# Reordered start-up, first gate/up chunk and mixer-to-FFN2 hand-over in a macaron transformer block

A Trainium2 kernel in Tile, reviewed for correctness before it was run.

## The reference

~~~python
import jax, jax.numpy as jnp
from jax import lax
import numpy as np
D_MODEL = 1024
BATCH = 1
SEQ = 512
DEPTH = 1
POOL_WINDOWS = (2, 4, 8, 16)
POOL_WIDTH = D_MODEL // 2
POOL_GROUP = POOL_WIDTH // len(POOL_WINDOWS)
HEAD_DIM = 64
N_HEADS = (D_MODEL // 2) // HEAD_DIM
N_KV_HEADS = 2
ATTN_WIDTH = N_HEADS * HEAD_DIM
KV_WIDTH = N_KV_HEADS * HEAD_DIM
WINDOW = 128
BLOCK = 128
ROPE_THETA = 500000.0
ROT_DIM = HEAD_DIM // 4
MIX_WIDTH = POOL_WIDTH + ATTN_WIDTH
IN_WIDTH = POOL_WIDTH + ATTN_WIDTH + 2 * KV_WIDTH
D_FF = 2816
EPS = 1e-6
NEG_INF = -1e30
kernel_name = "hybrid_pool_swa_macaron_block"
def rms_norm(x, g):
    xf = x.astype(jnp.float32)
    y = xf * lax.rsqrt(jnp.mean(xf * xf, axis=-1, keepdims=True) + EPS)
    return (y * g.astype(jnp.float32)).astype(x.dtype)
def swiglu(h, w_gu, w_down):
    gate, up = jnp.split(h @ w_gu, 2, axis=-1)
    return (jax.nn.silu(gate) * up) @ w_down
def pool_mix(u, w_pool, pool_scale):
    B, S, C = u.shape
    uf = u.astype(jnp.float32)
    cs = jnp.concatenate([jnp.zeros((B, 1, C), jnp.float32), jnp.cumsum(uf, axis=1)], axis=1)
    t = jnp.arange(S)
    outs = []
    for g, w in enumerate(POOL_WINDOWS):
        lo, hi = g * POOL_GROUP, (g + 1) * POOL_GROUP
        start = jnp.maximum(t + 1 - w, 0)
        cnt = (t + 1 - start).astype(jnp.float32)
        csg = cs[:, :, lo:hi]
        mean = (csg[:, 1:] - csg[:, start]) / cnt[None, :, None]
        outs.append(mean - uf[:, :, lo:hi])
    d = jnp.stack(outs, axis=2).astype(u.dtype)
    y = jnp.einsum('bsgc,gcd->bsgd', d, w_pool).reshape(B, S, POOL_WIDTH)
    return y * pool_scale
def apply_partial_rope(x, cos, sin):
    half = ROT_DIM // 2
    x1, x2 = x[..., :half], x[..., half:ROT_DIM]
    rot = jnp.concatenate([x1 * cos - x2 * sin, x2 * cos + x1 * sin], axis=-1)
    return jnp.concatenate([rot, x[..., ROT_DIM:]], axis=-1)
def swa_with_sinks(q, k, v, sinks):
    B, S = q.shape[0], q.shape[1]
    nb = S // BLOCK
    G = N_HEADS // N_KV_HEADS
    qb = q.reshape(B, nb, BLOCK, N_KV_HEADS, G, HEAD_DIM)
    pad = ((0, 0), (BLOCK, 0), (0, 0), (0, 0))
    kp = jnp.pad(k, pad).reshape(B, nb + 1, BLOCK, N_KV_HEADS, HEAD_DIM)
    vp = jnp.pad(v, pad).reshape(B, nb + 1, BLOCK, N_KV_HEADS, HEAD_DIM)
    kb = jnp.concatenate([kp[:, :-1], kp[:, 1:]], axis=2)
    vb = jnp.concatenate([vp[:, :-1], vp[:, 1:]], axis=2)
    s = jnp.einsum('bnqkgd,bnjkd->bnkgqj', qb, kb,
                   preferred_element_type=jnp.float32) * (HEAD_DIM ** -0.5)
    qi = jnp.arange(BLOCK)[:, None]
    kj = jnp.arange(2 * BLOCK)[None, :]
    diff = qi + BLOCK - kj
    band = (diff >= 0) & (diff < WINDOW)
    key_abs = jnp.arange(nb)[:, None] * BLOCK - BLOCK + kj
    valid = band[None] & (key_abs >= 0)[:, None, :]
    s = jnp.where(valid[None, :, None, None], s, NEG_INF)
    sink = jnp.broadcast_to(sinks.astype(jnp.float32).reshape(1, 1, N_KV_HEADS, G, 1, 1),
                            s.shape[:-1] + (1,))
    p = jax.nn.softmax(jnp.concatenate([s, sink], axis=-1), axis=-1)[..., :-1]
    o = jnp.einsum('bnkgqj,bnjkd->bnqkgd', p.astype(v.dtype), vb)
    return o.reshape(B, S, ATTN_WIDTH)
def token_mixer(h, cos, sin, w_in, w_pool, pool_scale, sinks, g_pool, g_attn, w_out):
    B, S, _ = h.shape
    z = h @ w_in
    u = z[..., :POOL_WIDTH]
    q = z[..., POOL_WIDTH:MIX_WIDTH].reshape(B, S, N_HEADS, HEAD_DIM)
    k = z[..., MIX_WIDTH:MIX_WIDTH + KV_WIDTH].reshape(B, S, N_KV_HEADS, HEAD_DIM)
    v = z[..., MIX_WIDTH + KV_WIDTH:].reshape(B, S, N_KV_HEADS, HEAD_DIM)
    pool_out = pool_mix(u, w_pool, pool_scale)
    q = apply_partial_rope(q, cos, sin)
    k = apply_partial_rope(k, cos, sin)
    attn_out = swa_with_sinks(q, k, v, sinks)
    y = jnp.concatenate([rms_norm(pool_out, g_pool), rms_norm(attn_out, g_attn)], axis=-1)
    return y @ w_out
def setup_inputs(seed: int = 0) -> dict:
    key = jax.random.key(seed)
    ks = jax.random.split(key, 24)
    f32 = jnp.float32
    def w(k, shape, fan_in):
        return jax.random.normal(k, shape, f32) * fan_in ** -0.5
    def gain(k, n):
        return 1.0 + 0.05 * jax.random.normal(k, (DEPTH, n), f32)
    x = jax.random.normal(ks[0], (BATCH, SEQ, D_MODEL), f32)
    offset = jax.random.randint(ks[1], (BATCH, 1), 0, 4096, jnp.int32)
    positions = offset + jnp.arange(SEQ, dtype=jnp.int32)[None, :]
    return {
        "x": x,
        "positions": positions,
        "ffn1_pre": gain(ks[2], D_MODEL),
        "ffn1_w_gu": w(ks[3], (DEPTH, D_MODEL, 2 * D_FF), D_MODEL),
        "ffn1_w_down": w(ks[4], (DEPTH, D_FF, D_MODEL), D_FF),
        "ffn1_post": gain(ks[5], D_MODEL),
        "mix_pre": gain(ks[6], D_MODEL),
        "w_in": w(ks[7], (DEPTH, D_MODEL, IN_WIDTH), D_MODEL),
        "w_pool": w(ks[8], (DEPTH, len(POOL_WINDOWS), POOL_GROUP, POOL_GROUP), POOL_GROUP),
        "pool_scale": 0.5 + 0.05 * jax.random.normal(ks[9], (DEPTH, POOL_WIDTH), f32),
        "sinks": 0.5 * jax.random.normal(ks[10], (DEPTH, N_HEADS), f32),
        "g_pool": gain(ks[11], POOL_WIDTH),
        "g_attn": gain(ks[12], ATTN_WIDTH),
        "w_out": w(ks[13], (DEPTH, MIX_WIDTH, D_MODEL), MIX_WIDTH),
        "mix_post": gain(ks[14], D_MODEL),
        "ffn2_pre": gain(ks[15], D_MODEL),
        "ffn2_w_gu": w(ks[16], (DEPTH, D_MODEL, 2 * D_FF), D_MODEL),
        "ffn2_w_down": w(ks[17], (DEPTH, D_FF, D_MODEL), D_FF),
        "ffn2_post": gain(ks[18], D_MODEL),
    }
def reference(x, positions, ffn1_pre, ffn1_w_gu, ffn1_w_down, ffn1_post,
              mix_pre, w_in, w_pool, pool_scale, sinks, g_pool, g_attn, w_out, mix_post,
              ffn2_pre, ffn2_w_gu, ffn2_w_down, ffn2_post):
    inv_freq = ROPE_THETA ** (-jnp.arange(0, ROT_DIM, 2, dtype=jnp.float32) / ROT_DIM)
    ang = positions.astype(jnp.float32)[..., None] * inv_freq
    cos = jnp.cos(ang)[:, :, None, :].astype(x.dtype)
    sin = jnp.sin(ang)[:, :, None, :].astype(x.dtype)
    for l in range(DEPTH):
        h = swiglu(rms_norm(x, ffn1_pre[l]), ffn1_w_gu[l], ffn1_w_down[l])
        x = x + 0.5 * rms_norm(h, ffn1_post[l])
        h = token_mixer(rms_norm(x, mix_pre[l]), cos, sin, w_in[l], w_pool[l], pool_scale[l],
                        sinks[l], g_pool[l], g_attn[l], w_out[l])
        x = x + rms_norm(h, mix_post[l])
        h = swiglu(rms_norm(x, ffn2_pre[l]), ffn2_w_gu[l], ffn2_w_down[l])
        x = x + 0.5 * rms_norm(h, ffn2_post[l])
    return x
_drawn_inputs = setup_inputs
def setup_inputs(seed=0):
    import zlib
    import numpy as np
    out = dict(_drawn_inputs(seed))
    spreads = {}
    factors = {'sinks': 8.0, 'ffn2_post': 3.684}
    for name, (base, spread) in spreads.items():
        noise = np.random.default_rng([zlib.crc32(name.encode()), seed]).standard_normal(out[name].shape)
        drawn = base * np.exp(spread * noise) if base else spread * noise
        out[name] = __import__('jax').numpy.asarray(drawn.astype(out[name].dtype))
    for name, factor in factors.items():
        out[name] = (out[name] * factor).astype(out[name].dtype)
    return out
~~~

## The kernel before

This version passed the check below.

Parts that the change does not touch are left out, as marked.

~~~python
from contextlib import ExitStack, contextmanager
import numpy as np
import concourse.bass as bass
import concourse.tile as tile
from concourse import mybir
from concourse._compat import with_exitstack
from concourse.masks import make_identity
F32 = mybir.dt.float32
BF16 = mybir.dt.bfloat16
F32R = mybir.dt.float32r
I32 = mybir.dt.int32
AF = mybir.ActivationFunctionType
ALU = mybir.AluOpType
AX = mybir.AxisListType
PSUM = bass.MemoryType.PSUM
P = 128
S = 512
D = 1024
NT = S // P
KD = D // P
FF = 2816
KF = FF // P
HD = 64
NH = 8
NKV = 2
PW = 512
NG = 4
WINDOWS = (2, 4, 8, 16)
ROT = 16
EPS = 1e-6
NEG = -1e30
CH = 256
NCH = FF // CH
TAIL = 4
PRODUCTS = (1, 5, 6, 3, 7, 2, 4)
BLOCKS = {1: (0, 0), 2: (1, 0), 3: (1, 1)}
CW = 256 + 16 * NG + 8
WB = 6
AB = 8
HB = 24
BIG = 8
AHEAD = 3
LAG = 1
SUMS = 10
WARM = 14
def shape_consts():
    c = np.zeros((P, CW), np.float32)
    i, j = np.arange(P)[:, None], np.arange(2 * P)[None, :]
    diff = i + P - j
    c[:, :256] = np.where((diff >= 0) & (diff < P), 0.0, NEG)
    for g, w in enumerate(WINDOWS):
        n = np.minimum(np.arange(16) + 1, w)
        c[:, 256 + 16 * g : 272 + 16 * g] = (np.float32(w) / n.astype(np.float32))[None, :]
    e = -np.arange(0, ROT, 2, dtype=np.float32) / np.float32(ROT)
    c[:, -8:] = np.power(np.float32(500000.0), e)[None, :]
    return c
@with_exitstack
def trunk_layer(
    ctx: ExitStack, tc: tile.TileContext, x, positions, ffn1_pre, ffn1_w_gu, ffn1_w_down,
    ffn1_post, mix_pre, w_in, w_pool, pool_scale, sinks, g_pool, g_attn, w_out, mix_post,
    ffn2_pre, ffn2_w_gu, ffn2_w_down, ffn2_post, consts, out,
):
    nc = tc.nc
    cp = ctx.enter_context(tc.tile_pool(name="cp", bufs=1))
    ap = ctx.enter_context(tc.tile_pool(name="ap", bufs=AB))
    wp = ctx.enter_context(tc.tile_pool(name="wp", bufs=WB))
    wk = ctx.enter_context(tc.tile_pool(name="wk", bufs=3))
    sm = ctx.enter_context(tc.tile_pool(name="sm", bufs=4))
    banks_of, slots_of = {}, {}
    def use_banks(name, bufs):
# ... lines 71 to 73 left out
        banks_of["pool"] = banks_of["stack"].enter_context(
            tc.tile_pool(name=name, bufs=bufs, space=PSUM, reuse_waits="tile")
        )
    def use_slots(name, bufs):
# ... lines 78 to 80 left out
        slots_of["pool"] = slots_of["stack"].enter_context(
            tc.tile_pool(name=name, bufs=bufs, reuse_waits="tile")
# ... lines 83 to 87 left out
    E = mybir.EngineType
    def in_order():
        return tc.manual_schedule(engines={E.PE, E.DVE, E.Activation, E.Pool})
    def bank(name):
        return banks_of["pool"].tile([P, 512], F32, tag="ps", name=name)
    def bank_pair(name):
        return banks_of["pool"].tile([P, 2, 512], F32, tag="pd", name=name)
    def slot(name, shape=(P, 512), dtype=F32):
        return slots_of["pool"].tile(list(shape), dtype, tag="h", name=name)
    def big(name, shape=(P, D)):
        return wk.tile(list(shape), F32, tag="big", bufs=BIG, name=name)
    class Weights:
        def __init__(self):
# ... lines 101 to 104 left out
            self.open = {}
        def add_load(self, key, src, shape):
            self.loads.append((key, src if isinstance(src, list) else [(slice(0, P), src)], shape))
            return len(self.loads)
        def add(self, name, make, need=None, into=None):
            self.index[name] = len(self.todo)
            self.todo.append((name, need or len(self.loads), make, into))
# ... lines 112 to 118 left out
        def split(self, name, shape):
            hi = wp.tile(list(shape), F32R, tag="hi", name=f"{name}_hi")
            lo = wp.tile(list(shape), F32R, tag="lo", name=f"{name}_lo")
            return hi, lo
        def begin(self):
            name, need, make, into = self.todo[self.made]
            self.load_to(need + self.run_ahead)
# ... lines 126 to 140 left out
            return lambda: engine.tensor_tensor(lo, src, hi.bitcast(F32), ALU.subtract)
        def make_to(self, n):
            while self.made < min(n, len(self.todo)):
                self.begin()()
        def more(self, n):
            self.make_to(self.made + n)
        def put(self, hi, lo):
            self.hi, self.lo = hi, lo
            self.more(1)
        def get(self, name, ahead=AHEAD):
            self.make_to(self.index[name] + 1 + ahead)
            return self.parts[name]
    W = Weights()
    def add_plain(key, src, shape):
        W.add_load(key, src, shape)
        W.add(key, lambda: W.raw[key])
    def add_gate_up(name, w_gu, c):
        def block(m, kh):
# ... lines 159 to 162 left out
        if c == 0:
            cut = [(slice(None), slice(None), slice(j * P, (j + 1) * P)) for j in range(2)]
            for m in range(2):
                for kh in range(2):
                    W.add_load(f"{name}_0{m}{kh}", block(m, kh), shape)
                for i in range(4):
                    j, kh = (i % 2, i // 2) if m else (i // 2, i % 2)
                    W.add(
                        f"{name}_c{m}{j}{kh}",
                        lambda m=m, kh=kh, j=j: W.raw[f"{name}_0{m}{kh}"][cut[j]],
                        into=(f"{name}_c{m}{kh}", shape, cut[j]),
                    )
            return
        src = {"a": block(0, 0), "b": block(0, 1), "c": block(1, 0), "d": block(1, 1)}
        raw, need = W.raw, {}
        key = {i: f"{name}_{c}{i}" for i in ("a", "b", "c", "d", "s1")}
        for i in "acdb":
            need[i] = W.add_load(key[i], src[i], shape)
        def plus(to, x, y):
            nc.vector.tensor_tensor(raw[key[to]], raw[key[x]], raw[key[y]], ALU.add)
            return raw[key[to]]
        def s1():
            raw[key["s1"]] = big(f"{key['s1']}", shape)
            plus("s1", "c", "d")
            plus("c", "a", "c")
            return raw[key["s1"]]
        for p, last, make in (
            (1, "a", lambda: raw[key["a"]]), (5, "d", s1), (2, "b", lambda: raw[key["b"]]),
            (6, "b", lambda: plus("a", "s1", "a")), (3, "b", lambda: plus("b", "a", "b")),
            (7, "b", lambda: raw[key["c"]]), (4, "b", lambda: raw[key["d"]]),
        ):
            W.add(f"{name}_{c}p{p}", make, need=need[last])
    def add_ffn(name, w_gu, w_down):
        for c in range(NCH):
            add_gate_up(name, w_gu, c)
        cut = w_down[0].rearrange("(q j p) n -> j p q n", j=2, p=P)
        for i in PRODUCTS:
            for q in range(0, NCH, 2):
                qs = slice(q, min(q + 2, NCH))
                if i in BLOCKS:
                    j, n = BLOCKS[i]
                    src = cut[j][:, qs, n * 512 : (n + 1) * 512]
                else:
                    src = wsums[name][i].rearrange("(q p) n -> p q n", p=P)[:, qs]
                add_plain(f"{name}_d{i}{q // 2}", src, [P, qs.stop - q, 512])
    dram = ctx.enter_context(tc.tile_pool(name="dram", bufs=1, space=bass.MemoryType.DRAM))
    wsums = {
        name: {i: dram.tile([FF // 2, 512], F32, name=f"{name}_t{i}") for i in (5, 6, 7, 4)}
        for name in ("f1", "f2")
    }
    def sum_steps(name, w_down):
        blocks = w_down[0].rearrange("(q j p) (m n) -> j m q p n", j=2, p=P, n=512)
        sums = {i: t.rearrange("(q p) n -> q p n", p=P) for i, t in wsums[name].items()}
        steps = []
        for i, first, second in (
            (5, blocks[0, 0], blocks[0, 1]), (7, blocks[1, 1], blocks[0, 1]),
            (6, blocks[0, 0], sums[7]), (4, sums[6], blocks[1, 0]),
        ):
            for q in range(0, NCH, 3):
                qs = range(q, min(q + 3, NCH))
                steps += [(sums[i][r], first[r], ALU.bypass) for r in qs]
                steps += [(sums[i][r], second[r], ALU.add) for r in qs]
        return steps
    def add_in(name, c0, w, kk):
        for q in range(KD // kk):
            src = w_in[0, q * kk * P : (q + 1) * kk * P, c0 : c0 + w]
            add_plain(f"{name}{q}", src.rearrange("(k p) c -> p k c", p=P), [P, kk, w])
    xs = [cp.tile([P, D], F32, name=f"x{t}") for t in range(NT)]
    def load_x(t):
        nc.sync.dma_start(xs[t], x[0, t * P : (t + 1) * P, :])
    load_x(0)
    g1 = [slot(f"g1{n}") for n in range(2)]
    for n in range(2):
        nc.sync.dma_start(g1[n], ffn1_pre[0:1, n * 512 : (n + 1) * 512].to_broadcast([P, 512]))
        if n == 0:
            load_x(1)
    warm = cp.tile([1, 2], F32, name="warm")
    nc.vector.memset(warm, 0.0)
    nc.scalar.activation(warm, warm, AF.Silu)
    ident = cp.tile([P, P], F32, name="ident")
    make_identity(nc, ident)
    half = cp.tile([P, 1], F32, name="half")
    nc.gpsimd.memset(half, -0.5)
    ones = cp.tile([P, 1], F32, name="ones")
    nc.gpsimd.memset(ones, 1.0)
    rows = wk.tile([12, P], F32, tag="sqs", bufs=2, name="rows")
    cols = cp.tile([P, 12], F32, name="cols")
    COL = {"ps": 0, "gp": 4, "ga": 8}
    def col(nm, k):
        return cols[:, COL[nm] + k : COL[nm] + k + 1]
    add_ffn("f1", ffn1_w_gu, ffn1_w_down)
    add_in("wq", PW, 512, 2)
    add_in("wkv", 2 * PW, 256, 4)
    add_in("wu", 0, 512, 2)
    for n in range(2):
        ns = slice(n * 512, (n + 1) * 512)
        for q in (2, 3, 0, 1):
            if q < 2:
                src = w_out[0, 2 * q * P : 2 * (q + 1) * P, ns].rearrange("(k p) c -> p k c", p=P)
            else:
                heads = w_out[0, PW:, ns].rearrange("(v j d) c -> v d j c", v=NKV, d=HD)
                js = slice(2 * (q - 2), 2 * (q - 1))
# ... lines 265 to 275 left out
    def power(ms, name):
        r = sm.tile([P, 1], F32, tag="r", name=f"r_{name}")
        nc.gpsimd.tensor_tensor(r, ms, half, ALU.pow)
        return r
    def mean_square(ss2, eps, name):
        ms = sm.tile([P, 1], F32, tag="ms", name=f"ms_{name}")
        nc.vector.scalar_tensor_tensor(ms, ss2[:, 0:1], eps, ss2[:, 1:2], ALU.add, ALU.add)
        return ms
    def squares(parts, mult, name, split=False):
        ss2 = sm.tile([P, 2], F32, tag="ss2", name=f"ss2_{name}")
        for n in range(2):
            if n == 1 and split:
                junk = wk.tile([P, 512], F32, tag="sg2", bufs=2, name=f"j_{name}{n}")
# ... lines 289 to 292 left out
            junk = wk.tile([P, 512], BF16, tag="junk", bufs=1, name=f"j_{name}{n}")
            nc.scalar.activation(junk, parts[n], AF.Square, scale=mult, accum_out=ss2[:, n : n + 1])
        return ss2
    def mm3(ps, wl, xr, first, last, open_=False):
        (wh, wlo), (xh, xlo) = wl, xr
        nc.tensor.matmul(ps, wh, xh, start=first, stop=False, skip_group_check=open_)
        nc.tensor.matmul(ps, wh, xlo, start=False, stop=False, skip_group_check=open_)
        nc.tensor.matmul(ps, wlo, xh, start=False, stop=last, skip_group_check=open_)
    def act_pair(name, shape=(P, 2, S)):
        hi = ap.tile(list(shape), F32R, tag="ahi", name=f"{name}_hi")
        lo = ap.tile(list(shape), F32R, tag="alo", name=f"{name}_lo")
        return hi, lo
    ROOT = 1.0 / 32.0
    def sizes(t, name, split=False):
        return squares([xs[t][:, :512], xs[t][:, 512:]], ROOT, f"{name}{t}", split)
    def scaled(t, r, g, name, between=lambda: None, xn=None):
        xn = xn or [slot(f"xn_{name}{t}{n}") for n in range(2)]
        for n in range(2):
# ... lines 311 to 331 left out
    def halves(g):
        return g[:, :512], g[:, 512:]
    def add_normed(t, tmp, r, dst=None):
        for n in range(2):
            at = slice(n * 512, (n + 1) * 512)
            nc.vector.scalar_tensor_tensor(xs[t][:, at], tmp[n], r, xs[t][:, at], ALU.mult, ALU.add)
            if dst is not None:
                nc.sync.dma_start(dst[:, at], xs[t][:, at])
    def quarters(name):
        parts = {(kh, th): act_pair(f"{name}b{kh}{th}", (P, 4, 256)) for kh in range(2) for th in range(2)}
        full = {
            (kh, th): [slot(f"{name}f{kh}{th}{q}", (P, 2, 256)) for q in range(2)]
            for kh in range(2) for th in range(2)
        }
        return parts, full
    def turned(t, kh, xn, name):
        ps = bank(f"tr_{name}{t}{kh}")
        for k in range(4):
            nc.tensor.transpose(
                ps[:, k * P : (k + 1) * P], xn[kh][:, k * P : (k + 1) * P], ident
            )
        return ps.rearrange("p (k t) -> p k t", k=4)
    def evacuate(src, t, kh, xq):
        at = slice((t % 2) * P, (t % 2 + 1) * P)
        hi, lo = xq[0][kh, t // 2]
        nc.scalar.mul(hi[:, :, at], src, -1.0)
        nc.vector.scalar_tensor_tensor(
            lo[:, :, at], src, -1.0, hi[:, :, at].bitcast(F32), ALU.mult, ALU.subtract
        )
    def keep(src, t, kh, xq):
        at = slice((t % 2) * P, (t % 2 + 1) * P)
        for q in range(2):
            nc.scalar.mul(xq[1][kh, t // 2][q][:, :, at], src[:, 2 * q : 2 * q + 2, :], -1.0)
    def transposes_ffn(t, xn, xq, name):
        for kh in range(2):
            src = turned(t, kh, xn, name)
            evacuate(src, t, kh, xq)
            keep(src, t, kh, xq)
    def token_sums(xq, name):
        parts, full = xq
        out = {1: parts[0, 0], 2: parts[1, 0], 3: parts[1, 1]}
        for p in (5, 6, 7, 4):
            out[p] = act_pair(f"{name}t{p}", (P, 4, 256))
        sums = {}
        for q in range(2):
            b11, b12, b21, b22 = (full[i][q] for i in ((0, 0), (0, 1), (1, 0), (1, 1)))
# ... lines 378 to 380 left out
            nc.vector.scalar_tensor_tensor(b21, b21, -1.0, b22, ALU.mult, ALU.subtract)
            sums[q] = {5: b11, 7: b12, 6: b22, 4: b21}
        for p in (5, 6, 7, 4):
            if p == 6:
                yield out
            hi, lo = out[p]
            for q in range(2):
                at = (slice(None), slice(2 * q, 2 * q + 2))
                nc.scalar.copy(hi[at], sums[q][p])
                nc.vector.tensor_tensor(lo[at], sums[q][p], hi[at].bitcast(F32), ALU.subtract)
    def product_late(ps, w, xt, first, last):
        for k in range(4):
            nc.tensor.matmul(ps, w[0][:, k], xt[0][:, k], start=first and k == 0, stop=False)
            nc.tensor.matmul(ps, w[1][:, k], xt[0][:, k], start=False, stop=False)
        for k in range(4):
            nc.tensor.matmul(ps, w[0][:, k], xt[1][:, k], start=False, stop=last and k == 3)
    def product(pair, half, w, xt, first=True, last=True):
        for j in range(2):
            at = slice(j * P, (j + 1) * P)
            for k in range(4):
                mm3(
                    pair[:, j, half], (w[0][:, k, at], w[1][:, k, at]), (xt[0][:, k], xt[1][:, k]),
                    first and k == 0, last and k == 3, True,
                )
    @contextmanager
    def behind(instructions):
        with ExitStack() as stack:
            for ins in instructions:
                stack.enter_context(tc.issue_after(ins))
            yield
    def gate_up(name, xq, hs, between):
        banks = {}
        def block(i):
            th, m, j = i // 4, (i // 2) % 2, i % 2
            if th == 0:
                banks[m, j] = bank(f"{name}_c{m}{j}")
            for kh in range(2):
                between(i, kh)
                product_late(
                    banks[m, j][:, th * 256 : (th + 1) * 256], W.get(f"{name}_c{m}{j}{kh}", 0),
                    xq[0][kh, th], kh == 0, kh == 1,
                )
        with in_order():
            for i in range(4):
                block(i)
        for i in range(4, 8):
            block(i)
        to_sum = token_sums(xq, name)
        xs_ = next(to_sum)
        W.hi, W.lo = nc.scalar, nc.vector
        W.run_ahead = 3
        W.more(2)
        use_slots(f"{name}_blocks", 1)
        pool = slots_of["pool"]
        for g in range(0, NCH, 4):
            nq = min(4, NCH - g)
            hs.append(pool.tile([P, 4, nq, 256], F32, tag=f"h{nq}", bufs=NCH // nq if nq == 4 else 1, name=f"{name}_h{g}"))
        for j in range(2):
            sg = wk.tile([P, 2, 256], F32, tag="sg2", bufs=2, name=f"{name}_s0{j}")
            nc.scalar.activation(sg, banks[0, j].rearrange("p (h t) -> p h t", h=2), AF.Silu, scale=-1.0)
            done = nc.vector.scalar_tensor_tensor(
                sg, banks[1, j].rearrange("p (h t) -> p h t", h=2), -1.0, sg, ALU.mult, ALU.mult
            )
            nc.gpsimd.tensor_copy(hs[0][:, 2 * j : 2 * j + 2, 0], sg)
        with behind([done.ins]):
            next(to_sum, None)
        use_banks(f"{name}_pairs", 4)
        def h_of(c):
            return [hs[c // 4][:, half::2, c % 4] for half in range(2)]
        a, b = slice(0, 256), slice(256, 512)
        last = None
        on_act, on_dve = [], []
        def operand(name):
            with behind(on_act[-LAG:][:1] + on_dve[-LAG:][:1]):
                return W.get(name)
        def multiply(px, h, sg):
            on_dve.append(nc.vector.tensor_tensor(h[0], px[:, :, a], sg[:, :, a], ALU.mult).ins)
            nc.vector.tensor_tensor(h[1], h[1], sg[:, :, b], ALU.mult)
        steps = sum_steps(name, {"f1": ffn1_w_down, "f2": ffn2_w_down}[name])
        def sum_some(c):
            tick = sm.tile([P, 1], F32, tag="r", name=f"{name}_k{c}")[:1]
            then = nc.gpsimd.tensor_copy(tick, hs[(c - 1) // 4][:1, 0, (c - 1) % 4, :1]).ins
            with behind([then]):
                for to, part, op in steps[:SUMS]:
                    nc.gpsimd.dma_start(to, part, accum_op=op, max_dma_last_dim=2048)
            del steps[:SUMS]
        def finish():
            px, w, h, sg = last
            product(px, a, w, xs_[4], False)
            multiply(px, h, sg)
        for c in range(1, NCH):
            if c == NCH - 1:
                W.run_ahead = 2
            nm = f"{name}_{c}p"
            px = bank_pair(f"{name}_x{c}")
            sg = wk.tile([P, 2, S], F32, tag="sg2", bufs=2, name=f"{name}_s{c}")
            h = h_of(c)
            product(px, a, operand(f"{nm}1"), xs_[1], last=False)
            on_act.append(nc.scalar.copy(sg[:, :, a], px[:, :, a]).ins)
            if last:
                finish()
                sum_some(c)
                if c == NCH - 1:
                    begin = [on_act[-2], on_dve[-1]]
            py = bank_pair(f"{name}_y{c}")
            product(py, a, operand(f"{nm}5"), xs_[5], last=False)
            on_act.append(nc.scalar.copy(h[1], py[:, :, a]).ins)
            pz = bank_pair(f"{name}_z{c}")
            product(pz, a, operand(f"{nm}2"), xs_[2])
            on_dve.append(nc.vector.tensor_tensor(sg[:, :, a], pz[:, :, a], sg[:, :, a], ALU.add).ins)
            product(px, a, operand(f"{nm}6"), xs_[6], False, False)
            on_act.append(nc.scalar.copy(sg[:, :, b], px[:, :, a]).ins)
            product(py, a, operand(f"{nm}3"), xs_[3], False)
            on_dve.append(nc.vector.tensor_tensor(sg[:, :, b], py[:, :, a], sg[:, :, b], ALU.add).ins)
            on_act.append(nc.scalar.activation(sg, sg, AF.Silu, scale=-1.0).ins)
            product(px, a, operand(f"{nm}7"), xs_[7], False, False)
            on_dve.append(nc.vector.tensor_tensor(h[1], px[:, :, a], h[1], ALU.add).ins)
            last = (px, operand(f"{nm}4"), h, sg)
        h, sg = last[2:]
        product(pz, b, last[1], xs_[4])
        nc.vector.tensor_tensor(h[1], h[1], sg[:, :, b], ALU.mult)
        on_act.append(nc.scalar.copy(h[0], px[:, :, a]).ins)
        nc.vector.tensor_tensor(h[0], pz[:, :, b], h[0], ALU.add)
        on_dve.append(nc.vector.tensor_tensor(h[0], h[0], sg[:, :, a], ALU.mult).ins)
        use_banks(f"{name}_banks", 8)
        return begin, [on_act[-1], on_dve[-1]]
    def down_proj(name, hs, ends, g_post, steps):
        forms = {}
        def form(i, g):
            a11, a21, a12, a22 = (hs[g][:, f] for f in range(4))
            if i == 5:
                nc.vector.tensor_tensor(a21, a22, a21, ALU.subtract)
# ... lines 513 to 537 left out
        def put_away(i):
            if i in (1, 5):
                kept[i] = wk.tile([P, 2, 512], F32, tag="sg2", bufs=2, name=f"{name}_p{i}")
                for t in range(2):
                    nc.scalar.copy(kept[i][:, t], into[i][t])
            elif i == 6:
                kept[i] = [slots_of["pool"].tile([P, 512], F32, tag="k", bufs=2, name=f"{name}_p6{t}") for t in range(2)]
# ... lines 545 to 553 left out
        sizes_ = sm.tile([P, 2 * NT], F32, tag="ls", bufs=2, name=f"{name}_sso")
# ... lines 555 to 559 left out
        def half_size(t, n):
            junk = wk.tile([P, 512], BF16, tag="junk", bufs=1, name=f"j_{name}po{t}{n}")
# ... lines 562 to 564 left out
        def half_gain(t, n):
            part = half_of(t, n)
            tmp[t, n] = part
            if t >= 2 and n == 0:
                tmp[t, n] = slots_of["pool"].tile([P, 512], F32, tag="k", bufs=2, name=f"{name}_n{t}")
# ... lines 570 to 575 left out
        NW = (NCH + 1) // 2
# ... lines 577 to 586 left out
        with in_order():
# ... lines 588 to 631 left out
            for n, w in enumerate(tail):
                multiply(i, n + 2, w, (1,))
                if n == 0:
                    then("begin", 2)
                    then("low", 2)
                    then("turn", 0)
                if n == 1:
                    then("begin", 3)
                    then("low", 3)
                    add_to_x(2)
                    then("turn", 1)
            then("begin", 4)
            half_size(3, 0)
            then("size", 2)
            then("low", 4)
            post_root(3)
            half_gain(3, 0)
# ... lines 649 to 651 left out
        return add_to_x
    xq = quarters("f1")
    zero = slot("zero", (P, 512), BF16)
    nc.vector.memset(zero, 0.0)
    spare = bank("spare")
    def idle_work(n):
        for _ in range(n):
            nc.tensor.matmul(spare, zero[:, :P], zero, start=True, stop=True)
    idle_work(WARM)
    early = {}
    def size_of(t, split=False):
        early["ss", t] = sizes(t, "a", split)
    def root_of(t):
        early["r", t] = power(mean_square(early["ss", t], EPS, f"a{t}"), f"a{t}")
    def norm(t, between=lambda: None):
        early["x", t] = scaled(t, early["r", t], g1, "a", between)
    def turn_x(t):
        for kh in range(2):
            early[t, kh] = turned(t, kh, early["x", t], "f1")
    def first_steps(i, kh):
        if (i, kh) == (0, 0):
            size_of(0, True)
            root_of(0)
            norm(0, lambda: (size_of(1, True), root_of(1)))
            turn_x(0)
            norm(1)
            turn_x(1)
            for t in range(2):
                for h in range(2):
                    evacuate(early[t, h], t, h, xq)
                    if h == 0:
                        W.put(nc.scalar, nc.gpsimd)
            for _ in range(2):
                W.put(nc.scalar, nc.gpsimd)
            for h in range(2):
                keep(early[0, h], 0, h, xq)
            size_of(2)
            for _ in range(2):
# ... lines 690 to 721 left out
    cst = cp.tile([P, CW], F32, name="cst")
    nc.sync.dma_start(cst, consts)
    mask = cst[:, :256]
    posi = sm.tile([P, NT], I32, tag="posi", bufs=1, name="posi")
    nc.sync.dma_start(posi, positions.rearrange("o (t p) -> p (o t)", p=P))
    posf = sm.tile([P, NT], F32, tag="posf", bufs=1, name="posf")
# ... lines 728 to 730 left out
    TR = [P, NT, 8]
    def trig(name):
        return cp.tile(TR, F32, name=name)
# ... lines 734 to 737 left out
    MAGIC = 12582912.0
# ... lines 739 to 754 left out
    snk = cp.tile([P, NH], F32, name="snk")
# ... lines 756 to 763 left out
    def norm1(t):
        xn = ap.tile([P, 2, 512], F32, tag=("ahi", "alo")[t % 2], name=f"xn_b{t}")
        xns[t] = scaled(t, roots1[t], g3, "b", xn=[xn[:, n] for n in range(2)])
    def turn1(t):
        if t == 0:
            xT2.extend(act_pair(f"xT2_{i}") for i in range(4))
# ... lines 770 to 777 left out
    )
    def project(ps, t, nm, per):
        for k in range(KD):
            xh, xl = xT2[k // 2]
# ... lines 782 to 787 left out
    osq = {}
    def qkv_block(t, between):
        pq = bank(f"pq{t}")
        project(pq, t, "wq", 2)
# ... lines 792 to 796 left out
    def qkv_out(t):
# ... lines 798 to 806 left out
        RS = [P, NH + NKV, 2, 8]
        a = wk.tile(RS, F32, tag="ra", bufs=1, name=f"ra{t}")
        b = wk.tile(RS, F32, tag="rb", bufs=1, name=f"rb{t}")
# ... lines 810 to 842 left out
    def tops(t, parts=(0, 1)):
        if 0 in parts:
            banks, nk = scored[t]
            m = sm.tile([P, NH], F32, tag="m", bufs=2, name=f"m{t}")
# ... lines 847 to 859 left out
        nm = sm.tile([P, NH], F32, tag="nm", bufs=2, name=f"nm{t}")
        nc.vector.tensor_scalar(nm, m, -1.0, None, ALU.mult)
        es = sm.tile([P, NH], F32, tag="es", bufs=2, name=f"es{t}")
        nc.vector.tensor_tensor(es, snk, nm, ALU.add)
        scored[t] = (sc, nm, es)
    def exps(t, half):
        if half == 0:
            sc, nm, es = scored[t]
            nc.scalar.activation(es, es, AF.Exp)
            ls = sm.tile([P, NH], F32, tag="ls", bufs=2, name=f"ls{t}")
# ... lines 870 to 899 left out
    def values(t, v):
# ... lines 901 to 907 left out
        if v == 1:
            osq[t] = wk.tile([P, 4, P], F32, tag="sg2", bufs=2, name=f"osq{t}")
# ... lines 910 to 918 left out
    def attn_rms(t):
# ... lines 920 to 923 left out
        r = sm.tile([P, 1], F32, tag="ra", name=f"ra{t}")
        ms = sm.tile([P, 1], F32, tag="ms", name=f"msa{t}")
# ... lines 926 to 954 left out
    def pool_mid(g):
        cur, u = ds[g]
        nc.vector.scalar_tensor_tensor(u, cur, 1.0 / WINDOWS[g], u, ALU.mult, ALU.subtract)
        dh, dl = slot(f"dh{g}", dtype=F32R), slot(f"dl{g}", dtype=F32R)
        nc.scalar.copy(dh, u)
        nc.vector.tensor_tensor(dl, u, dh.bitcast(F32), ALU.subtract)
        ds[g] = (dh, dl)
    def pool_out(g, first=False):
        py = bank(f"py{g}")
        mm3(py, (wph[:, g], wpl[:, g]), ds.pop(g), True, True)
        hi, lo = yT[g // 2]
        sc = col("gp", g)
        nc.scalar.activation(hi[:, g % 2], py, AF.Copy, scale=sc)
        sq = sqp if first else wk.tile([P, S], F32, tag="sg2", bufs=2, name=f"sqp{g}")
        nc.scalar.activation(sq, py, AF.Square, scale=col("ps", g))
        nc.vector.scalar_tensor_tensor(
            lo[:, g % 2], py, sc, hi[:, g % 2].bitcast(F32), ALU.mult, ALU.subtract
        )
        if not first:
            nc.vector.tensor_tensor(sqp, sqp, sq, ALU.add)
    wpr = wk.tile([P, NG, P], F32, tag="sg2", bufs=2, name="wpr")
    nc.sync.dma_start(wpr, w_pool[0].rearrange("g c d -> c g d"))
    wph, wpl = slot("wph", (P, NG, P), F32R), slot("wpl", (P, NG, P), F32R)
    yT = [None, None] + [act_pair(f"yT{i}") for i in (2, 3)]
    pi = [pool_in(g) for g in range(NG)]
    def run(g):
        next(pi[g])
    def mixer():
        with in_order():
            root1(2)
            W.more(1)
            norm1(2)
            add_to_x(3)
            size1(3)
            qkv_block(0, lambda: turn1(2))
            root1(3)
            norm1(3)
        nc.scalar.copy(wph, wpr)
        nc.gpsimd.tensor_tensor(wpl, wpr, wph.bitcast(F32), ALU.subtract)
        qkv_out(0)
        pcols = bank("pcols")
        nc.tensor.transpose(pcols[:, :12], rows, ident[:12, :12])
        nc.vector.tensor_copy(cols, pcols[:, :12])
        nc.vector.tensor_tensor(cols[:, 4:8], cols[:, 0:4], cols[:, 4:8], ALU.mult)
        qkv_block(1, lambda: transposes(3, xns[3], xT2, "mx"))
        qkv_out(1)
        turn(0)
        W.run_ahead = 2
        W.lo = nc.gpsimd
        qkv_block(2, lambda: (scores(0), tops(0), turn(1), exps(0, 0), exps(0, 1)))
        qkv_out(2)
        normalise(0)
        qkv_block(3, lambda: (W.more(2), scores(1), tops(1), turn(2), exps(1, 0)))
        W.more(2)
        turn_probs(0, 0)
        turn_probs(0, 1)
        exps(1, 1)
        qkv_out(3)
        run(3)
        normalise(1)
# ... lines 1015 to 1017 left out
        pool_sums(3)
        values(0, 0)
        values(0, 1)
        turn(3)
        exps(2, 0)
# ... lines 1023 to 1070 left out
    def pool_rms():
# ... lines 1072 to 1076 left out
        msp = sm.tile([P, NT], F32, tag="msp", bufs=1, name="msp")
        nc.vector.tensor_scalar(msp, pss[:, :NT], 1.0 / PW, EPS, ALU.mult, ALU.add)
        nc.gpsimd.tensor_tensor(rpt, msp, half.to_broadcast([P, NT]), ALU.pow)
    rpt = sm.tile([P, NT], F32, tag="rpt", bufs=1, name="rpt")
    hm = {(t, n): slot(f"hm{t}{n}") for n in range(2) for t in range(NT)}
    g4 = gain(mix_post, "g4")
    g5 = halves(gain(ffn2_pre, "g5"))
    def gather(t, n, grp):
        ps = bank(f"po{n}{t}{grp}")
        at = slice(t * P, (t + 1) * P)
        for i in range(4):
# ... lines 1088 to 1094 left out
    sums = {t: sm.tile([P, 2], F32, tag="mss", name=f"mss{t}") for t in range(NT)}
    def attn_part(t, n, ps):
        nc.scalar.activation(hm[t, n], ps, AF.Copy, scale=ra[t])
    def pool_part(t, n, ps, between=lambda: None):
        nc.vector.scalar_tensor_tensor(hm[t, n], ps, rpt[:, t : t + 1], hm[t, n], ALU.mult, ALU.add)
        junk = wk.tile([P, 512], BF16, tag="junk", bufs=1, name=f"j_mo{n}{t}")
        nc.scalar.activation(junk, hm[t, n], AF.Square, scale=ROOT, accum_out=sums[t][:, n : n + 1])
        between()
        nc.vector.tensor_tensor(hm[t, n], hm[t, n], g4[:, n * 512 : (n + 1) * 512], ALU.mult)
    later, xq2 = {}, []
    def root_late(t):
        later["r", t] = power(mean_square(later["ss", t], EPS, f"c{t}"), f"c{t}")
    def normed(t):
        later["x", t] = scaled(t, later["r", t], g5, "c")
    def turn_late(t):
        for kh in range(2):
            later[t, kh] = turned(t, kh, later["x", t], "f2")
        for kh in range(2):
            evacuate(later[t, kh], t, kh, xq2)
    def keep_late(t):
        for kh in range(2):
            keep(later[t, kh], t, kh, xq2)
    def output():
        W.hi, W.lo = nc.scalar, nc.vector
        W.run_ahead = 1
        for t in range(3):
            attn_part(t, 0, gather(t, 0, 1))
            if t:
                pool_out(2 - t)
        last = gather(3, 0, 1)
        attn_rms(3)
        attn_part(3, 0, last)
        pool_rms()
        W.more(2)
        for t in range(NT):
            if t == 1:
                W.more(2)
            pool_part(t, 0, gather(t, 0, 0))
        W.more(2)
        for t in range(NT):
            attn_part(t, 1, gather(t, 1, 1))
            if t == 0:
                W.more(2)
            if t == 2:
                xq2.extend(quarters("f2"))
            if t >= 2:
                turn_late(t - 2)
            if t:
                later["ss", t - 1] = sizes(t - 1, "c")
            if t >= 2:
                keep_late(t - 2)
            pool_part(t, 1, gather(t, 1, 0), (lambda: root_late(t - 1)) if t else (lambda: None))
            if t:
                normed(t - 1)
            rr = power(mean_square(sums[t], EPS, f"mo{t}"), f"mo{t}")
            for n in range(2):
                at = slice(n * 512, (n + 1) * 512)
                nc.vector.scalar_tensor_tensor(
                    xs[t][:, at], hm[t, n], rr, xs[t][:, at], ALU.mult, ALU.add
                )
    def last_steps(i, kh):
        if (i, kh) == (0, 0):
            mixer()
            output()
            later["ss", 3] = sizes(3, "c")
            root_late(3)
            W.put(nc.scalar, nc.gpsimd)
            normed(3)
            W.put(nc.scalar, nc.vector)
            W.put(nc.scalar, nc.gpsimd)
            W.put(nc.scalar, nc.vector)
        if (i, kh) == (1, 0):
            turn_late(2)
            keep_late(2)
        if (i, kh) == (3, 0):
            turn_late(3)
            keep_late(3)
    hs2 = []
    ends = gate_up("f2", xq2, hs2, last_steps)
    g6 = gain(ffn2_post, "g6")
    down_proj("f2", hs2, ends, g6, {})
_INS = [
    "x", "positions", "ffn1_pre", "ffn1_w_gu", "ffn1_w_down", "ffn1_post", "mix_pre", "w_in",
    "w_pool", "pool_scale", "sinks", "g_pool", "g_attn", "w_out", "mix_post", "ffn2_pre",
    "ffn2_w_gu", "ffn2_w_down", "ffn2_post",
]
def kernel(**inputs):
    import concourse.bacc as _bacc
    from concourse.bass_utils import run_bass_kernel_spmd as _run
    nc = _bacc.Bacc("TRN2", target_bir_lowering=False, num_devices=1, dynamic_dma_scratch_size=1024)
    arrays, args = {}, []
    for name in _INS:
        a = np.ascontiguousarray(inputs[name])
        arrays[f"in_{name}"] = a
        args.append(nc.dram_tensor(f"in_{name}", a.shape, mybir.dt.from_np(a.dtype), kind="ExternalInput").ap())
    c = shape_consts()
    arrays["shape_consts"] = c
    args.append(nc.dram_tensor("shape_consts", c.shape, F32, kind="ExternalInput").ap())
    args.append(nc.dram_tensor("out_0", (1, S, D), F32, kind="ExternalOutput").ap())
    with tile.TileContext(nc, schedule_with_timeline_sim=True) as tc:
        with tc.manual_schedule(engines={mybir.EngineType.PE}):
            trunk_layer(tc, *args)
    r = _run(nc, [arrays], core_ids=[0])
    return r.results[0]["out_0"]
~~~

## The change

The change shortens the stretches where the tensor engine waits. The first norm gain arrives as one 4 KiB row and is broadcast into two PSUM banks by a ones-row matmul, which replaces two 128-partition broadcast loads and part of the warm-up work. In chunk 1 of each gate/up projection the `b` block is loaded earlier and product 2 runs before product 5. In the mixer and output phases, QKV post-processing, transposes, weight splits and norm steps move to points where their engine would otherwise stall; the order is steered with `behind` and `W.begin`.

~~~diff
--- before.py
+++ after.py
@@ -41,9 +41,9 @@
 BIG = 8
 AHEAD = 3
 LAG = 1
 SUMS = 10
-WARM = 14
+WARM = 4
 def shape_consts():
     c = np.zeros((P, CW), np.float32)
     i, j = np.arange(P)[:, None], np.arange(2 * P)[None, :]
     diff = i + P - j
@@ -175,9 +175,9 @@
             return
         src = {"a": block(0, 0), "b": block(0, 1), "c": block(1, 0), "d": block(1, 1)}
         raw, need = W.raw, {}
         key = {i: f"{name}_{c}{i}" for i in ("a", "b", "c", "d", "s1")}
-        for i in "acdb":
+        for i in "abcd" if c == 1 else "acdb":
             need[i] = W.add_load(key[i], src[i], shape)
         def plus(to, x, y):
             nc.vector.tensor_tensor(raw[key[to]], raw[key[x]], raw[key[y]], ALU.add)
             return raw[key[to]]
@@ -185,14 +185,15 @@
             raw[key["s1"]] = big(f"{key['s1']}", shape)
             plus("s1", "c", "d")
             plus("c", "a", "c")
             return raw[key["s1"]]
-        for p, last, make in (
-            (1, "a", lambda: raw[key["a"]]), (5, "d", s1), (2, "b", lambda: raw[key["b"]]),
-            (6, "b", lambda: plus("a", "s1", "a")), (3, "b", lambda: plus("b", "a", "b")),
-            (7, "b", lambda: raw[key["c"]]), (4, "b", lambda: raw[key["d"]]),
-        ):
-            W.add(f"{name}_{c}p{p}", make, need=need[last])
+        make = {
+            1: lambda: raw[key["a"]], 5: s1, 2: lambda: raw[key["b"]], 6: lambda: plus("a", "s1", "a"),
+            3: lambda: plus("b", "a", "b"), 7: lambda: raw[key["c"]], 4: lambda: raw[key["d"]],
+        }
+        last = {1: "a", 5: "d", 2: "b"}
+        for p in (1, 2, 5, 6, 3, 7, 4) if c == 1 else (1, 5, 2, 6, 3, 7, 4):
+            W.add(f"{name}_{c}p{p}", make[p], need=need[last[p]] if p in last else max(need.values()))
     def add_ffn(name, w_gu, w_down):
         for c in range(NCH):
             add_gate_up(name, w_gu, c)
         cut = w_down[0].rearrange("(q j p) n -> j p q n", j=2, p=P)
@@ -229,14 +230,15 @@
             add_plain(f"{name}{q}", src.rearrange("(k p) c -> p k c", p=P), [P, kk, w])
     xs = [cp.tile([P, D], F32, name=f"x{t}") for t in range(NT)]
     def load_x(t):
         nc.sync.dma_start(xs[t], x[0, t * P : (t + 1) * P, :])
+    g1row = wk.tile([1, D], F32, tag="sg2", bufs=2, name="g1row")
+    nc.scalar.dma_start(g1row, ffn1_pre[0:1, :])
     load_x(0)
-    g1 = [slot(f"g1{n}") for n in range(2)]
-    for n in range(2):
-        nc.sync.dma_start(g1[n], ffn1_pre[0:1, n * 512 : (n + 1) * 512].to_broadcast([P, 512]))
-        if n == 0:
-            load_x(1)
+    load_x(1)
+    onerow = wk.tile([1, P], F32, tag="ra", bufs=1, name="onerow")
+    nc.vector.memset(onerow, 1.0)
+    g1 = []
     warm = cp.tile([1, 2], F32, name="warm")
     nc.vector.memset(warm, 0.0)
     nc.scalar.activation(warm, warm, AF.Silu)
     ident = cp.tile([P, P], F32, name="ident")
@@ -354,11 +356,11 @@
     def evacuate(src, t, kh, xq):
         at = slice((t % 2) * P, (t % 2 + 1) * P)
         hi, lo = xq[0][kh, t // 2]
         nc.scalar.mul(hi[:, :, at], src, -1.0)
-        nc.vector.scalar_tensor_tensor(
+        return nc.vector.scalar_tensor_tensor(
             lo[:, :, at], src, -1.0, hi[:, :, at].bitcast(F32), ALU.mult, ALU.subtract
-        )
+        ).ins
     def keep(src, t, kh, xq):
         at = slice((t % 2) * P, (t % 2 + 1) * P)
         for q in range(2):
             nc.scalar.mul(xq[1][kh, t // 2][q][:, :, at], src[:, 2 * q : 2 * q + 2, :], -1.0)
@@ -407,9 +409,9 @@
         with ExitStack() as stack:
             for ins in instructions:
                 stack.enter_context(tc.issue_after(ins))
             yield
-    def gate_up(name, xq, hs, between):
+    def gate_up(name, xq, hs, between, hold=lambda: []):
         banks = {}
         def block(i):
             th, m, j = i // 4, (i // 2) % 2, i % 2
             if th == 0:
@@ -428,9 +430,10 @@
         to_sum = token_sums(xq, name)
         xs_ = next(to_sum)
         W.hi, W.lo = nc.scalar, nc.vector
         W.run_ahead = 3
-        W.more(2)
+        with behind(hold()):
+            W.make_to(W.index[f"{name}_1p5"] + 1)
         use_slots(f"{name}_blocks", 1)
         pool = slots_of["pool"]
         for g in range(0, NCH, 4):
             nq = min(4, NCH - g)
@@ -448,9 +451,9 @@
         def h_of(c):
             return [hs[c // 4][:, half::2, c % 4] for half in range(2)]
         a, b = slice(0, 256), slice(256, 512)
         last = None
-        on_act, on_dve = [], []
+        on_act, on_dve = [], [done.ins]
         def operand(name):
             with behind(on_act[-LAG:][:1] + on_dve[-LAG:][:1]):
                 return W.get(name)
         def multiply(px, h, sg):
@@ -481,14 +484,17 @@
                 finish()
                 sum_some(c)
                 if c == NCH - 1:
                     begin = [on_act[-2], on_dve[-1]]
-            py = bank_pair(f"{name}_y{c}")
-            product(py, a, operand(f"{nm}5"), xs_[5], last=False)
-            on_act.append(nc.scalar.copy(h[1], py[:, :, a]).ins)
-            pz = bank_pair(f"{name}_z{c}")
-            product(pz, a, operand(f"{nm}2"), xs_[2])
-            on_dve.append(nc.vector.tensor_tensor(sg[:, :, a], pz[:, :, a], sg[:, :, a], ALU.add).ins)
+            for p in (2, 5) if c == 1 else (5, 2):
+                if p == 5:
+                    py = bank_pair(f"{name}_y{c}")
+                    product(py, a, operand(f"{nm}5"), xs_[5], last=False)
+                    on_act.append(nc.scalar.copy(h[1], py[:, :, a]).ins)
+                    continue
+                pz = bank_pair(f"{name}_z{c}")
+                product(pz, a, operand(f"{nm}2"), xs_[2])
+                on_dve.append(nc.vector.tensor_tensor(sg[:, :, a], pz[:, :, a], sg[:, :, a], ALU.add).ins)
             product(px, a, operand(f"{nm}6"), xs_[6], False, False)
             on_act.append(nc.scalar.copy(sg[:, :, b], px[:, :, a]).ins)
             product(py, a, operand(f"{nm}3"), xs_[3], False)
             on_dve.append(nc.vector.tensor_tensor(sg[:, :, b], py[:, :, a], sg[:, :, b], ALU.add).ins)
@@ -657,8 +663,12 @@
     def idle_work(n):
         for _ in range(n):
             nc.tensor.matmul(spare, zero[:, :P], zero, start=True, stop=True)
     idle_work(WARM)
+    for n in range(2):
+        g1.append(bank(f"g1{n}"))
+        nc.tensor.matmul(g1[n], onerow, g1row[:, n * 512 : (n + 1) * 512], start=True, stop=True)
+    idle_work(2)
     early = {}
     def size_of(t, split=False):
         early["ss", t] = sizes(t, "a", split)
     def root_of(t):
@@ -983,21 +993,22 @@
         with in_order():
             root1(2)
             W.more(1)
             norm1(2)
+            qkv_block(0, lambda: None)
+            qkv_out(0)
             add_to_x(3)
             size1(3)
-            qkv_block(0, lambda: turn1(2))
             root1(3)
             norm1(3)
         nc.scalar.copy(wph, wpr)
         nc.gpsimd.tensor_tensor(wpl, wpr, wph.bitcast(F32), ALU.subtract)
-        qkv_out(0)
         pcols = bank("pcols")
         nc.tensor.transpose(pcols[:, :12], rows, ident[:12, :12])
         nc.vector.tensor_copy(cols, pcols[:, :12])
         nc.vector.tensor_tensor(cols[:, 4:8], cols[:, 0:4], cols[:, 4:8], ALU.mult)
-        qkv_block(1, lambda: transposes(3, xns[3], xT2, "mx"))
+        qkv_block(1, lambda: turn1(2))
+        turn1(3)
         qkv_out(1)
         turn(0)
         W.run_ahead = 2
         W.lo = nc.gpsimd
@@ -1109,12 +1120,18 @@
     def turn_late(t):
         for kh in range(2):
             later[t, kh] = turned(t, kh, later["x", t], "f2")
         for kh in range(2):
-            evacuate(later[t, kh], t, kh, xq2)
+            later["evac"] = evacuate(later[t, kh], t, kh, xq2)
     def keep_late(t):
         for kh in range(2):
             keep(later[t, kh], t, kh, xq2)
+    def after(t):
+        if t:
+            root_late(t - 1)
+        later["rr"] = power(mean_square(sums[t], EPS, f"mo{t}"), f"mo{t}")
+        if t:
+            normed(t - 1)
     def output():
         W.hi, W.lo = nc.scalar, nc.vector
         W.run_ahead = 1
         for t in range(3):
@@ -1136,42 +1153,47 @@
             if t == 0:
                 W.more(2)
             if t == 2:
                 xq2.extend(quarters("f2"))
-            if t >= 2:
-                turn_late(t - 2)
+            if t == 3:
+                turn_late(1)
             if t:
                 later["ss", t - 1] = sizes(t - 1, "c")
-            if t >= 2:
-                keep_late(t - 2)
-            pool_part(t, 1, gather(t, 1, 0), (lambda: root_late(t - 1)) if t else (lambda: None))
-            if t:
-                normed(t - 1)
-            rr = power(mean_square(sums[t], EPS, f"mo{t}"), f"mo{t}")
+            if t == 3:
+                W.more(2)
+            pool_part(t, 1, gather(t, 1, 0), lambda: after(t))
+            if t == 3:
+                lows = [W.begin(), W.begin()]
+                keep_late(0)
             for n in range(2):
                 at = slice(n * 512, (n + 1) * 512)
                 nc.vector.scalar_tensor_tensor(
-                    xs[t][:, at], hm[t, n], rr, xs[t][:, at], ALU.mult, ALU.add
+                    xs[t][:, at], hm[t, n], later["rr"], xs[t][:, at], ALU.mult, ALU.add
                 )
+            if t == 2:
+                turn_late(0)
+        return lows
     def last_steps(i, kh):
         if (i, kh) == (0, 0):
             mixer()
-            output()
+            lows = output()
             later["ss", 3] = sizes(3, "c")
+            keep_late(1)
+            for low in lows:
+                low()
             root_late(3)
-            W.put(nc.scalar, nc.gpsimd)
             normed(3)
-            W.put(nc.scalar, nc.vector)
-            W.put(nc.scalar, nc.gpsimd)
-            W.put(nc.scalar, nc.vector)
         if (i, kh) == (1, 0):
             turn_late(2)
+        if (i, kh) == (2, 0):
+            W.run_ahead = 3
+            W.more(1)
+        if (i, kh) == (3, 1):
+            turn_late(3)
             keep_late(2)
-        if (i, kh) == (3, 0):
-            turn_late(3)
             keep_late(3)
     hs2 = []
-    ends = gate_up("f2", xq2, hs2, last_steps)
+    ends = gate_up("f2", xq2, hs2, last_steps, lambda: [later["evac"]])
     g6 = gain(ffn2_post, "g6")
     down_proj("f2", hs2, ends, g6, {})
 _INS = [
     "x", "positions", "ffn1_pre", "ffn1_w_gu", "ffn1_w_down", "ffn1_post", "mix_pre", "w_in",
~~~

## The check

The check is the build for the chip, then a run in the instruction-level simulator with its race detector on. The run must end, and the outputs must be finite and agree with the reference within bounds. The ways it can end:

A. it passes
B. a data race: two accesses to the same memory (SBUF, PSUM or DRAM) that nothing orders, a PSUM bank conflict among them
C. a semaphore race: a wait that different increments can meet, or an increment or clear that is not ordered with a wait and can change what the wait sees
D. deadlock or hang: instructions wait on each other for ever, whether the build finds the cycle, the simulator stops, or the run times out
E. NaN or inf turns up in an output or on the way
F. wrong values: finite, but they differ from the reference by more than the check allows
G. a read of memory that was never written or still holds another tile's data, or an access out of bounds
H. the build refuses the kernel: no space, an operand or instruction that the hardware rules do not allow, or a check of the builder such as low-precision accumulation
I. the chip stops the program with an error

## The review, before the run

Part of the code is left out, so some closures rest on inference from the visible lines.

**PSUM at the start.** `g1.append(bank(f"g1{n}"))` holds two banks until `norm(3)`.
- At (0,0) the live banks are `spare`, two `g1`, four `tr_*` and `c00`: 8, against the `bufs=8` seen for the later single-bank pool.
- `spare` ends at `idle_work(2)` unless hidden steps reuse it, and `keep(early[0, h]...)` frees two more.
- Later, four `c` banks, two `g1` and two for t=2 make 8. The t=3 transposes need `norm(3)`, which is also the last reader of `g1`.

**Operands of the broadcast.**
- `onerow` is fully memset and `g1row` fully loaded. The matmul is fp32 with K=1 and N=512, one bank each, and multiplying by 1.0 is exact.
- `g1row` is 4096 B, equal to other `sg2` tiles. Its slot frees after the matmuls, ahead of the split junk tiles. `onerow` (512 B) fits the `ra` slot (640 B).
- The body of `scaled` is hidden. On VectorE it has one PSUM tensor input, which is legal. On GpSimd the build would refuse it, as the Trainium skill's PSUM page says.

**Chunk 1 order.** Todo order (1,2,5,6,3,7,4) matches the operand order.
- `b` is read by p2 before p3 overwrites it. `a` is read by p1 and by `plus("c", "a", "c")` before p6 overwrites it.
- `max(need.values())` equals the old need of `b` for the other chunks. The lambdas capture no loop variable.
- `sg[a]` still receives P1 then P2. `px` and `py` accumulate the same terms. Pairs x, z, y and the next x fill four slots, as before.

**`big` slots (8).** For p5, `d` is now the fourth load. With `run_ahead = 3` the live tiles are a, b, c, d, 2a, 2c, 2d and then `s1`: exactly 8. One foreign tile held here would deadlock, because `a` frees only after p6, which needs `s1`. In FFN2, `g4` and `g5` are dead by then (`normed(3)`) and `g6` is created after `gate_up`. In FFN1 `g1` was never in this tag.

**`hi`/`lo` slots (6).** Four c0 tiles plus 1p1, 1p2 and 1p5 make 7. All eight blocks are already on PE's list, so the seventh tile waits only for earlier matmuls. In `output`, four wo1 tiles plus c00 and c01 make 6. c010 and c011 reuse open tiles, c10 is opened by the new `more(2)` after `gather(3, 1, 1)`, and c11 is opened by `W.begin()` after the last `gather(3, 1, 0)`. The new `more(2)` plus two `begin` replace the four removed `put` calls.

**Mixer.** `turn1(2)` and `turn1(3)` precede `qkv_block(2)` and `qkv_block(3)`. Block 0 reads only t=0 columns.

The risk is that `qkv_out(0)` now stands before `add_to_x(3)` in an ordered region. The `k` slot of token tile 3, and perhaps another accumulator, stays held longer. The old blocks pool is 2×16 + 12 + 2×2 = 48 KiB, the same as 24 slots of 2 KiB. A slot written in `qkv_out(0)` that lands on that `k` tile would wait for `add_to_x(3)`. About 22 other slots are free of it, and no visible allocation in `qkv_out` uses `sg2`.

**Output and last steps.**
- `after(t)` runs after both columns of `sums[t]` exist and after `later["ss", t-1]` is set. `normed(t-1)` reads `xs[t-1]`, updated one trip earlier. `lambda: after(t)` is called in the same trip.
- Banks at t=3: four transposes and one gather. At (3,1): four `c`, two for t=2 and two for t=3, exactly 8, then the keeps free them.
- t=2 and t=3 are evacuated before block 4 reads `th=1`. `keep_late(2)` and `keep_late(3)` precede `token_sums`.
- `hold()` runs after `turn_late(3)`, so `later["evac"]` exists. Its edges point backwards on DVE.

**Races and numerics.** Tile derives the waits from accesses, and no manual semaphore is added. The sums keep their terms.

Least trusted: `qkv_out(0)` ahead of `add_to_x(3)`, then the exact 8-of-8 counts.

Chances: A 79%, B 2%, C 1%, D 8%, E 1%, F 3%, G 2%, H 4%, I 0%.
Forecast: A.

## The result

The version passed the check. It also gave the right result on a Trainium2 chip.

## Which parts matter

Each of these was run through the same check:

- the change without its part at lines 45 to 194 (from `WARM = 14`) of the kernel before: passed the check
- the change without its part at lines 661 to 994 (from `early = {}`) of the kernel before: was refused by the build ("IndexError: list index out of range /   line 420, in block: between(i, kh) /   line 681, in first_steps: norm(0, lambda: (size_of(1, True), root_of(1)))")

## Why

**The gain broadcast.** `g1 = []` is filled only by `g1.append(bank(f"g1{n}"))`, which stands before `early = {}`. Leaving out the part at lines 661 to 994 left the list empty, and `norm(0, ...)` failed with "IndexError: list index out of range". The two halves of this edit belong together.

In the full change both matmuls precede the first transposes in PE order. Their operands come from the `g1row` DMA and the `onerow` memset. Each has `start=True` in its own bank, so it disturbs no open accumulation group. `scaled` then reads the gain from PSUM. Its body is left out, but the build accepted it, and GpSimd may not read PSUM.

Both rows borrow slots from shared tags (`sg2`, and `ra` of pool `wk`). Their last readers are these early matmuls, so each slot is released by a matmul that stands early in PE's order.

**Chunk 1 order.** The run without the part at lines 45 to 194 also passed. There the lists still ran `acdb` and (1, 5, 2, ...), while `gate_up` already used product 2 before 5. `W.get` makes everything up to the named index, so this neighbouring swap is tolerated. Agreement between the two orders is not a correctness condition here.

What does matter is the in-place sums. Product 1 must be split before `plus("a", "s1", "a")`, and product 2 before `plus("b", "a", "b")`. Both list orders keep that. Making 3 before 2 would split an already changed `b` and give wrong values (not run).

**Sums in the output phase.** `pool_part` calls `between()` after the `AF.Square` activation that writes `sums[t][:, n : n + 1]`. So `after(t)` reads both columns after their writes. Calling it before that activation would read column 1 unwritten (not run). `lambda: after(t)` is called in the trip that creates it, so `t` has the right value.

**Split weights.** `lows = [W.begin(), W.begin()]` defers the low halves. `last_steps` calls `low()` inside `between(i, kh)`, and `block` calls `between` before `W.get(...)`. The low halves are therefore traced before the matmuls that read them.

**Banks at (3, 1).** Four `c` banks, two for token tile 2 and two for token tile 3 make eight. The pool's size at that point is inferred from `use_banks(f"{name}_banks", 8)`. In code order the holder comes first: `turn_late(2)` fills two banks, which `keep_late(2)` releases. The waiter would be `turn_late(3)`. Its evacuation on ScalarE stands before `keep_late(2)` in the ordered region. A ninth live bank could make the last of the transposes wait for `keep_late(2)`, which would wait for that evacuation (not run). `turn_late(3)` also comes before block 4, the first reader of the `th=1` operands.

**Edges.** `hold()` is evaluated after all eight blocks are traced, so `later["evac"]` exists. It is an earlier VectorE instruction than the ones held behind it. The seed `[done.ins]` in `on_dve` likewise points backwards.

**Not settled.** No run isolates `qkv_out(0)` before `add_to_x(3)`. The left-out run that covered it stopped earlier, at the IndexError. Nothing shown gives the margin in `big`, `hi` and `lo`; on that point the pass shows only that the build found no deadlock and the run ended.

## On a chip

A simulator pass leaves open whether the chip's own timing and PSUM state agree, since the accumulate bits keep what an earlier kernel left (the Trainium skill, "PSUM — Partial Sum Buffer"). The new broadcast matmuls use `start=True`, which rests on the code. This version also gave the right result on a Trainium2 chip.

## The review in hindsight

The forecast was right. Steps it rested on were the counts of banks and `big` tiles, the order of `after(t)` against both columns of `sums[t]`, and the check that the edges from `hold()` point backwards.

Two closures need a remark. "Todo order (1,2,5,6,3,7,4) matches the operand order" is true of the change but not a necessary condition: the run with the old lists passed with mismatched orders, because `W.get` makes everything up to the named index. The statement that multiplying by 1.0 "is exact" for the fp32 matmul has no support in the code; the check shows only agreement within bounds.

The review also left the `ahi` and `alo` slots (`AB = 8`) uncounted, although the new order transposes the `xn_b` tiles of token tiles 2 and 3 at later points. The pass closes that for this version. The place it trusted least, `qkv_out(0)` ahead of `add_to_x(3)`, is covered by the pass of the whole and by that of the version without the part at lines 45 to 194, which also contained it; neither isolates it.

## What to carry to other kernels

When a tile's creation moves away from its first use, check that the new place is traced before every reader: the partial version, in which nothing filled `g1`, was refused by the build. When products are reordered, separate the orders that matter (in-place sums against the splits that read the old value) from those that the fetch routine tolerates. When an evacuation is delayed in an ordered region, count live banks at that point and see whether the instruction that frees one stands behind an instruction that needs one. A PSUM operand in place of an SBUF one must stay off GpSimd.
